# A change to a kernel

A Trainium2 kernel in raw Bass. Each change is traced through the code before it is run; then its result is given, and at the end why.

## The inputs

From the reference program:

~~~python
D_MODEL = 1024
BATCH = 1
SEQ = 128
DEPTH = 2
DEC_BATCH = 1
DEC_SEQ = 256
PAST_LEN = 128
GRID_W = 64
EPS = 1e-6
NEG_INF = -1e30
N_HEADS = 8
N_KV_HEADS = 2
GQA_GROUP = N_HEADS // N_KV_HEADS
HEAD_DIM = 64
ATTN_WIDTH = N_HEADS * HEAD_DIM
KV_WIDTH = N_KV_HEADS * HEAD_DIM
WINDOW = 128
BLOCK = 128
ROPE_THETA = 10000.0
SSD_HEADS = 8
SSD_HEADDIM = 64
SSD_WIDTH = SSD_HEADS * SSD_HEADDIM
SSD_GROUPS = 2
D_STATE = 64
BC_WIDTH = SSD_GROUPS * D_STATE
D_CONV = 5
CHUNK = 128
XBC_WIDTH = SSD_WIDTH + 2 * BC_WIDTH
MIX_WIDTH = ATTN_WIDTH + SSD_WIDTH
IN_WIDTH = ATTN_WIDTH + 2 * KV_WIDTH + XBC_WIDTH + SSD_WIDTH + 2 * SSD_HEADS
N_EXPERTS = 16
N_EXPERT_GROUPS = 4
EXPERTS_PER_GROUP = N_EXPERTS // N_EXPERT_GROUPS
TOP_K = 2
D_FF = 256
kernel_name = 'hybrid_diffusion_ssd_swa_moe_step'
~~~

The reference program's inputs, by name, type and shape:

~~~text
x_prompt: float32 [1, 128, 1024]
x_sample: float32 [1, 256, 1024]
cache_k: float32 [1, 2, 128, 2, 64]
cache_v: float32 [1, 2, 128, 2, 64]
state_ssm: float32 [1, 2, 2, 8, 64, 64]
c: float32 [1, 1024]
c_ctx: float32 [1024]
norm1_w: float32 [2, 1024]
norm2_w: float32 [2, 1024]
final_norm_w: float32 [1024]
w_ada: float32 [2, 1024, 6144]
b_ada: float32 [2, 6144]
w_in: float32 [2, 1024, 2064]
conv_w: float32 [2, 5, 768]
conv_b: float32 [2, 768]
attn_sink: float32 [2, 8]
dt_bias: float32 [2, 2, 8]
a_log: float32 [2, 2, 8]
d_skip: float32 [2, 8]
ssd_norm_w: float32 [2, 512]
w_out: float32 [2, 1024, 1024]
w_router: float32 [1024, 16]
router_bias: float32 [16]
w_gate: float32 [2, 16, 1024, 256]
w_up: float32 [2, 16, 1024, 256]
w_down: float32 [2, 16, 256, 1024]
~~~

## The kernel

This version passes the check below. Parts that the changes do not touch are left out, as marked.

~~~python
import concourse.bass as bass
from concourse import mybir
from contextlib import ExitStack
import numpy as np
P = 128
DM = 1024
KT = DM // P
DEPTH = 2
NT = 3
H = 8
HD = 64
KVH = 2
# ... lines 13 to 16 left out
XM = 6
# ... lines 18 to 77 left out
    last = []
# ... lines 79 to 103 left out
SCALE = HD ** -0.5
def hybrid_step(nc, x_prompt, x_sample, cache_k, cache_v, state_ssm, c, c_ctx, norm1_w, norm2_w,
# ... lines 106 to 113 left out
    with ctx:
        def sb(name, *shape):
            return ctx.enter_context(nc.sbuf_tensor(name, [P, *shape], fp32))
        def sem(name):
            return ctx.enter_context(nc.semaphore(name))
        ring = sb("ring", SLOTS, UNIT)
        x = sb("x", NT, DM)
        xn = sb("xn", NT, DM)
# ... lines 122 to 133 stand in the diff
        xdt = lambda d, t: xdt_at[2 * t + d]
        conv = sb("conv", XM, CONVW)
        gate_at = ((xpad[:, 0:DM], xpad[:, DM:2 * DM]),
# ... lines 137 to 150 stand in the diff
        fnw = xgT[:, 1, :]
        first_y = (xg[3], xpad[:, 0:DM], xpad[:, DM:2 * DM])
# ... lines 153 to 155 left out
        y_rows = qkv[:, :, :].rearrange("p t c -> p (t c)")[:, 0:2 * DM].rearrange("p (b c) -> p b c", b=2)
# ... lines 157 to 163 left out
        ident = sb("ident", P)
# ... lines 165 to 196 left out
        ckv = sb("ckv", 2, DEPTH, P)
# ... lines 198 to 201 left out
        epst = sb("epst", 4)
# ... lines 203 to 207 left out
        es = sb("es", NT, H)
        rs = sb("rs", NT, H)
        den = sb("den", NT, H)
# ... lines 211 to 248 left out
        bank = [ctx.enter_context(nc.psum_tensor(f"bank{i}", [P, 512], fp32)) for i in range(8)]
        landed = [sem(f"landed{i}") for i in range(SLOTS)]
        s_rows, s_x, s_small, s_state = sem("rows_landed"), sem("x_landed"), sem("small_landed"), sem("state_landed")
        s_snw, s_fnw = sem("snw_landed"), sem("fnw_landed")
        s_const = sem("consts_made")
        s_pool, s_dve = sem("pool_step"), sem("dve_step")
        s_zero, s_ctxs, s_order = sem("borders_zeroed"), sem("ctx_state_copied"), sem("expert_order_made")
        s_prmT, s_prm, s_a = sem("prm_transposed"), sem("prm_copied"), sem("a_made")
        s_ada, s_row, s_rowT, s_mod = (sem(n) for n in (
            "ada_mm", "ada_rows_copied", "ada_transposed", "mod_made"))
        s_ss, s_rstd, s_xn, s_tr, s_hA, s_hD = (sem(n) for n in (
            "sumsq_made", "rstd_made", "xn_made", "xn_transposed", "hT_by_act", "hT_by_dve"))
        s_amod = sem("amod_made")
        s_q, s_kv, s_xbc, s_z = sem("q_mm"), sem("kv_mm"), sem("xbc_mm"), sem("z_mm")
# ... lines 263 to 270 stand in the diff
        s_xtr, s_xtc, s_g, s_gm = sem("xs_transposed"), sem("xs_copied"), sem("g_mm"), sem("g_masked")
        s_xdt, s_xw, s_st, s_stc, s_snx = (sem(n) for n in (
            "xdt_made", "xw_made", "state_mm", "state_copied", "state_next"))
        s_sto, s_stoc, s_yoff, s_cdec, s_btw, s_dexp, s_scm, s_y = (sem(n) for n in (
            "state_out_transposed", "state_out_copied", "yoff_mm", "decay_sums", "between_made", "decay_exp",
            "decay_scores", "y_mm"))
        s_brows = sem("bada_rows_landed")
        s_yv, s_gss, s_grs, s_ssd = (sem(n) for n in (
# ... lines 279 to 286 stand in the diff
        o_gated = sem("over_gated")
        s_iota, s_sel, s_pos, s_oh, s_idm, s_idx, s_yidx = (sem(n) for n in (
            "iotas_made", "experts_chosen", "positions_mm", "selections_made", "slot_sums_mm",
            "slot_tokens_made", "result_rows_made"))
        s_bt, s_btc, s_h = sem("h_transposed_back"), sem("h_rows_copied"), sem("h_rows_stored")
        gathered = [sem(f"gathered{i}") for i in range(4)]
        s_tx, s_xgc, s_gu, s_sil, s_hid, s_th, s_htc, s_dn, s_yc = (sem(n) for n in (
            "xg_transposed", "xgT_copied", "gate_up_mm", "silu_done", "hid_made", "hid_transposed",
            "hidT_copied", "down_mm", "y_copied"))
        y_stored = [sem(f"y_stored{i}") for i in range(2)]
        combined = [sem(f"results_gathered{i}") for i in range(NT)]
        RESULT_STEPS = 11
        s_rounds, o_pass, o_step, o_rows, o_add, o_c, o_pos, o_sel, o_c0 = (sem(n) for n in (
            "rounds_counted", "over_passed", "over_step", "over_rows", "over_added", "over_results", "over_positions", "over_column", "over_ids_copied"))
        o_oh, o_idm, o_idx, o_w, o_g, o_tx, o_xgc, o_gu, o_sil, o_hid, o_th, o_htc, o_dn, o_yc, o_yst = (
            sem("over_" + n) for n in ("onehot", "ids_mm", "idx", "weights", "gathered", "xg_transposed",
                                       "xgT_copied", "gate_up_mm", "silu", "hid", "hid_transposed",
                                       "hidT_copied", "down_mm", "y_copied", "y_stored"))
        s_y_out, s_yst, s_out = sem("final_made"), sem("y_stored"), sem("stored")
        def slot(u):
            return ring[:, SLOT[u], :].rearrange("p (k n) -> p k n", k=KT)
# ... lines 308 to 311 left out
        def bc(v, w):
            return v.unsqueeze(2).broadcast_to([v.shape[0], v.shape[1], w])
        def rep(v, n):
            return v.unsqueeze(1).broadcast_to([v.shape[0], n, v.shape[1]])
        def heads(v, n=H):
            return v.rearrange("p (h c) -> p h c", h=n)
        def tile_at(t):
            return (0, 132, 260)[t]
        def grp(t):
# ... lines 321 to 334 stand in the diff
        norm_bank = lambda k, t: FIRST_BANK[t] if k == 0 else NORM_BANK[k % 2][t]
        BACK_BANK = ((3, 4), (0, 1), (5, 6))
# ... lines 337 to 340 left out
        list_of = lambda e: next(i for i, (a, b) in enumerate(LISTS) if a <= e < b)
        STORES = 2 + 4
        onesP = one[:, 0:1].broadcast_to([P, P])
        ones_b = one_b[:, 0:1].broadcast_to([P, P])
        F0, F1, F2, F3, F4 = 100, 450, 550, 650, 1000
# ... lines 346 to 352 left out
        def overflow(eng, l, step, start=None, stop=None, end=None, more=None):
# ... lines 354 to 369 left out
        def _(sp):
# ... lines 371 to 452 left out
            for t in range(NT):
                sp.wait_ge(s_y_out, t + 1)
                dst = y_prompt[0] if t == 0 else y_sample[0, (t - 1) * P:t * P, :]
                sp.dma_start(dst, xn[:, t, :]).then_inc(s_yst, 16)
# ... lines 457 to 459 left out
        def _(pool):
            n = [0]
            def step(ins):
                n[0] += 1
                ins.then_inc(s_pool, 1)
                pool.wait_ge(s_pool, n[0])
            pool.memset(ident[:, :], 0.0)
# ... lines 467 to 469 left out
            pool.memset(amask[:, :, :], 0.0)
            pool.memset(cpad[:, :], 0.0)
# ... lines 472 to 477 stand in the diff
            pool.iota(iota[:, CAP:CAP + 3], pattern=[[0, 3]], base=0, channel_multiplier=1)
            pool.iota(iota[:, CAP + 3:CAP + 6], pattern=[[P, 3]], base=-NT * P, channel_multiplier=0)
            pool.iota(iota[:, CAP + 6:CAP + 6 + E], pattern=[[CAP, E]], base=-1, channel_multiplier=0)
            at = {r: b * CAP + HALF * i for b, (p, part) in enumerate(BLOCKS) if RANK_AT[p]
                  for i, r in enumerate(RANK_AT[p][k] for k in part)}
# ... lines 483 to 485 left out
            pool.affine_select(out=earlier[:, :, :], in_=earlier[:, :, :], compare_op=ALU.is_gt, fill=0.0, base=0,
                               pattern=[[1, 4], [-1, 4]], channel_multiplier=0)
            pool.affine_select(out=ident[:, :], in_=ident[:, :], compare_op=ALU.not_equal, fill=1.0, base=0,
                               pattern=[[-1, P]], channel_multiplier=1)
            pool.affine_select(out=tri[:, 0, :], in_=tri[:, 0, :], compare_op=ALU.is_ge, fill=0.0, base=0,
# ... lines 491 to 517 left out
            def norm_rstd(k):
                l, w = k // 2, k % 2
                for t in range(NT):
# ... lines 521 to 530 left out
                    pool.tensor_tensor(rstd[:, k, t:t + 1], v, epst[:, 0:1], ALU.pow).then_inc(s_rstd, 1)
            for l in range(DEPTH):
# ... lines 533 to 551 left out
                for t in (1, 2):
# ... lines 553 to 556 left out
                    x1, x2 = v[:, :, 0:FREQ], v[:, :, FREQ:HD]
                    co, si = (rep(rope[:, i, t - 1, :], 10) for i in range(2))
                    x2s, x2c = (work[:, 2 * (t - 1) + i, 0:320].rearrange("p (h d) -> p h d", d=FREQ)
                                for i in range(2))
                    pool.tensor_tensor(o[:, :, 0:FREQ], x1, co, ALU.mult)
                    pool.tensor_tensor(o[:, :, FREQ:HD], x1, si, ALU.mult)
# ... lines 563 to 565 left out
                    pool.tensor_tensor(o[:, :, FREQ:HD], o[:, :, FREQ:HD], x2c, ALU.add).then_inc(s_rope, 1)
                if l == 0:
                    small_loads(later_small)
                def between_made(q):
# ... lines 570 to 579 stand in the diff
                    for d in range(2):
                        last = pool.tensor_tensor(heads(xdt(d, t)), heads(xs_tok[:, t, :]),
                                                  bc(dt[:, d, t, :], HD), ALU.mult)
                last.then_inc(s_xdt, 1)
                pool.wait_ge(s_xdt, l + 1)
                pool.wait_ge(s_ecs, l + 1)
# ... lines 586 to 591 stand in the diff
                for q in range(3, 2 * NT):
                    t, d = (q - 3) // 2, (q - 3) % 2
                    pool.wait_ge(s_cdec, 12 * l + 4 * t + d + 3)
                    between_made(q)
                for t in range(NT):
                    pool.wait_ge(s_gss, NT * l + t + 1)
                    step(pool.tensor_scalar(gss[:, t, :], gss[:, t, :], 1.0 / 256, EPS, ALU.mult, ALU.add))
                    pool.tensor_tensor(grs[:, t, :], gss[:, t, :], epst[:, 0:2], ALU.pow).then_inc(s_grs, 1)
# ... lines 600 to 638 left out
        def _(act):
# ... lines 640 to 652 left out
            act.activation(prm[:, 0:120], bank[0][:, 0:120], ACT.Copy).then_inc(s_prm, 1)
# ... lines 654 to 656 left out
            def ada_rows(i):
                act.wait_ge(s_ada, ADA_CUT[i])
                act.activation(ada_part, bank[ADA_BANK][:, :], ACT.Copy).then_inc(s_row, 1)
            def sumsq(k, t):
# ... lines 661 to 665 left out
                act.activation(xn[:, t, :], x[:, t, :], ACT.Square,
                               accum_out=ss[:, k, t:t + 1]).then_inc(s_ss, 1)
# ... lines 668 to 675 stand in the diff
                act.wait_ge(s_amod, k + 1)
                act.wait_ge(s_tr, 2 * NT * k + 2 * t + 1)
                for kt in range(KT // 2):
                    last = act.activation(hT[:, kt, t * P:(t + 1) * P],
                                          bank[norm_bank(k, t)[0]][:, kt * P:(kt + 1) * P], ACT.Identity,
# ... lines 681 to 687 stand in the diff
                act.activation(gate_cols[:, 0:n, :],
                               bank[ADA_BANK][0:2 * KT, 0:n * P].rearrange("r (n c) -> r n c", n=n),
                               ACT.Copy).then_inc(s_gtc, 1)
# ... lines 691 to 696 stand in the diff
                for w in range(2):
                    for g in range(2):
                        dma(gate_at[w][g], gate_dram[2 * l + w, g].rearrange("b c -> (b c)").partition_broadcast(P)
                            ).then_inc(s_gate[w], 16)
            for l in range(DEPTH):
# ... lines 702 to 707 left out
                for t in range(NT):
                    act.wait_ge(s_q, NT * l + t + 1)
                    act.activation(qkv[:, t, 0:AW].rearrange("p (j a d) -> p a j d", a=2, d=HD),
                                   bank[t][:, :].rearrange("p (a j d) -> p a j d", a=2, d=HD),
                                   ACT.Copy).then_inc(s_qc, 1)
                if l == 0:
                    act.wait_ge(s_small, 16 * SMALL[0])
                    act.activation(vec[:, :, 16:32], vec[:, :, 16:32], ACT.Exp).then_inc(s_a, 1)
                act.wait_ge(s_zero, l + 1)
                for m in range(XM):
                    act.wait_ge(s_xbc, XM * l + m + 1)
                    b = bank[(6 + m) % 8]
                    act.activation(xpd[:, m, 2:2 + P], b[:, 0:P], ACT.Copy)
                    act.activation(xpd[:, m, 134:390], b[:, P:3 * P], ACT.Copy).then_inc(s_xbcc, 1)
                    if m == 1:
                        act.wait_ge(s_dt1, 2 * l + 1)
                        act.activation(dtu[:, :, :, :], dtu[:, :, :, :], ACT.Exp, scale=-1.0).then_inc(s_dt2, 1)
# ... lines 725 to 727 left out
                for m in range(XM):
                    act.wait_ge(s_conv, XM * l + m + 1)
                    act.activation(conv[:, m, :], conv[:, m, :], ACT.Silu).then_inc(s_silu, 1)
                for t in range(NT):
                    act.wait_ge(s_z, NT * l + t + 1)
                    act.activation(mixed[:, t, 512:1024], bank[4 + t][:, :], ACT.Silu).then_inc(s_zc, 1)
                act.wait_ge(s_kvc, KV * l + KV_AT[0])
                dma(new_k[0, l].rearrange("s k d -> s (k d)"), qkv[:, 0, 512:640]).then_inc(s_out, 16)
                dma(new_v[0, l].rearrange("s k d -> s (k d)"), qkv[:, 0, 640:768]).then_inc(s_out, 16)
                for i in range(4):
                    act.wait_ge(s_qtr, 4 * l + i + 1)
                    if i < 3:
                        last = act.activation(qT[:, i, :, :].rearrange("p a b -> p (a b)"), bank[i][:, :], ACT.Copy)
                    else:
                        for a in range(2):
                            r = slice(HD * a, HD * (a + 1))
# ... lines 744 to 755 stand in the diff
                    act.wait_ge(s_xtr, 5 * l + i + 1)
                    dst = xs_tok[:, i, :] if i < NT else b_tok[:, :, :].rearrange("p t c -> p (t c)")
                    act.activation(dst, bank[i][:, 0:512 if i < NT else NT * P], ACT.Copy).then_inc(s_xtc, 1)
                act.wait_ge(s_xtr, 5 * l + 5)
                act.activation(init_st[:, :, :].rearrange("p d c -> p (d c)"), bank[4][:, :],
                               ACT.Copy).then_inc(s_stc, 1)
                act.wait_ge(s_cs, l + 1)
                act.activation(ecs[:, :, :, :], cs[:, :, :, :], ACT.Exp)
                act.activation(etot[:, :, :, :], tot[:, :, :, :], ACT.Exp)
                act.activation(wend[:, :, :, :], wend[:, :, :, :], ACT.Exp).then_inc(s_ecs, 1)
                act.wait_ge(s_sto, l + 1)
                act.activation(st_out, bank[2][:, :], ACT.Copy).then_inc(s_stoc, 1)
# ... lines 768 to 773 left out
                for k in range(12):
                    act.wait_ge(s_cdec, 12 * l + k + 1)
                    if k >= 2:
                        act.wait_ge(s_scm, 12 * l + k - 1)
# ... lines 778 to 787 stand in the diff
                    if t == 1:
                        modulated(k, 0)
                    sumsq_half(k, t, 1)
                def rows_copied(t):
                    for hf in range(2):
                        act.wait_ge(s_bt, 6 * l + 2 * t + hf + 1)
                        act.activation(xn[:, t, :].rearrange("p (k q) -> p k q", k=KT)[:, :, hf * HALF:(hf + 1) * HALF],
                                       bank[BACK_BANK[t][hf]][:, :].rearrange("p (q k) -> p k q", k=KT),
                                       ACT.Copy).then_inc(s_btc, 1)
                def rows_stored(t):
                    act.wait_ge(s_btc, 6 * l + 2 * t + 2)
                    dma(h_rows[t * P:(t + 1) * P, :], xn[:, t, :]).then_inc(s_h, 16)
# ... lines 800 to 804 left out
                act.activation(router_exp, logits, ACT.Exp, scale=-1.0).then_inc(s_re, 1)
# ... lines 806 to 811 left out
                def store(e, b):
                    act.wait_ge(s_dn, e + (NB * l + 1))
                    act.wait_ge(y_stored[b], 16 * (min(e // 2, stores_of(b)) + stores_of(b) * l + 1))
                    for hf in range(2):
                        act.activation(y_buf(e)[:, hf * 512:(hf + 1) * 512], bank[5 + hf][:, :],
                                       ACT.Copy).then_inc(s_yc, 1)
# ... lines 818 to 821 left out
                def weighted(t):
                    act.wait_ge(combined[t], 32 * (l + 1))
                    act.activation(acc[:, t, :], acc[:, t, :], ACT.Copy, scale=wt[:, 1, t:t + 1]).then_inc(s_w1, 1)
                act.wait_ge(s_tx, NB * l + 1)
                act.activation(xgT[:, 0, 512:1024], bank[4][:, :], ACT.Copy).then_inc(s_xgc, 1)
# ... lines 827 to 842 left out
                def again(e, q):
# ... lines 844 to 846 left out
                    for hf in range(2):
                        act.activation(over_rows[:, hf * 512:(hf + 1) * 512], bank[5 + hf][:, :],
                                       ACT.Copy).then_inc(o_yc, 1)
# ... lines 850 to 859 left out
        def _(dve):
            n = [0]
            def step(ins):
                n[0] += 1
                ins.then_inc(s_dve, 1)
                dve.wait_ge(s_dve, n[0])
# ... lines 866 to 902 left out
            def normed(k, t):
                dve.wait_ge(s_rstd, NT * k + t + 1)
                dve.tensor_scalar(xn[:, t, :], x[:, t, :], rstd[:, k, t:t + 1], None, ALU.mult).then_inc(s_xn, 1)
# ... lines 906 to 915 left out
            for l in range(DEPTH):
# ... lines 917 to 925 left out
                def key_value(t):
                    dve.wait_ge(s_kv, KV * l + KV_AT[t])
                    dve.tensor_copy(qkv[:, t, 512:768], bank[3 + t][:, 0:256]).then_inc(s_kvc, 1)
# ... lines 929 to 943 left out
                for m in range(XM):
                    dve.wait_ge(s_xbcc, XM * l + m + 1)
# ... lines 946 to 953 left out
                    ins.then_inc(s_conv, 1)
# ... lines 955 to 961 left out
                step(dve.reciprocal(dtv[:, :, :, :], dtv[:, :, :, :]))
# ... lines 963 to 969 left out
                ins.then_inc(s_da, 1)
                def masked(t, h):
# ... lines 972 to 978 stand in the diff
                def maxima(t):
                    dve.wait_ge(s_scc, 24 * l + 8 * (t + 1))
                    step(dve.scalar_tensor_tensor(out=mx[:, t, :], in0=mx[:, t, :], scalar=SCALE,
# ... lines 982 to 1008 stand in the diff
                dve.tensor_tensor(wend[:, :, :, :], tot[:, :, :, :], cs[:, :, :, :], ALU.subtract).then_inc(s_cs, 1)
                for d in range(2):
                    for g in range(2):
                        ins = dve.tensor_tensor(gm[:, d, :, g, :], heads(g_psum(g), NT),
# ... lines 1013 to 1018 left out
                for d, t in STATES[2:]:
                    for g in range(2):
                        r = slice(g * HD, (g + 1) * HD)
# ... lines 1022 to 1034 left out
                def finish(t):
# ... lines 1036 to 1057 left out
                    ins.then_inc(s_gss, 1)
# ... lines 1059 to 1064 left out
                    ins.then_inc(s_ssd, 1)
                dve.wait_ge(s_snw, 16 * (l + 1))
                for k in range(12):
                    decayed(k)
                    if k == 9:
# ... lines 1070 to 1078 stand in the diff
                        k = 2 * t + hf
                        dve.wait_ge(s_o, 6 * l + k + 1)
                        dve.tensor_tensor(work[:, k % 4, :], bank[k][:, :],
                                          gate_at[0][grp(t)][:, hf * 512:(hf + 1) * 512], ALU.mult).then_inc(s_oc, 1)
                        dve.wait_ge(s_oc, 6 * l + k + 1)
                        xx = x[:, t, hf * 512:(hf + 1) * 512]
                        dve.tensor_tensor(xx, xx, work[:, k % 4, :], ALU.add).then_inc(s_x1, 1)
# ... lines 1086 to 1257 left out
                def copy_rows(e, b):
                    dve.wait_ge(s_tx, e + (NB * l + 1))
                    for hf in range(2 if e else 1):
                        dve.tensor_copy(xgT[:, b, hf * 512:(hf + 1) * 512], bank[3 + hf][:, :]).then_inc(s_xgc, 1)
# ... lines 1262 to 1338 left out
                def late_added(t):
                    dve.wait_ge(s_add, NT * l + t + 1)
                    for hf in range(2):
                        cols = slice(hf * 512, (hf + 1) * 512)
# ... lines 1343 to 1381 left out
        def _(pe):
            mm, tr = pe.matmul, pe.transpose
# ... lines 1384 to 1388 left out
            tr(bank[0][:, 0:120], prm_rows[0:120, :], ident[0:120, 0:120]).then_inc(s_prmT, 1)
# ... lines 1390 to 1404 left out
            def fill(l, share):
                a, b = ADA_CUT[l:l + 2]
                ada(a + (b - a) * share // 1000)
# ... lines 1408 to 1417 left out
            def norm_transposes(k, t):
                if k == 0 and t == 0:
                    pe.wait_ge(s_prm, 1)
                if k % 2 and t == 1:
                    pe.wait_ge(s_oc, 2 * NT * (k // 2) + 2)
# ... lines 1423 to 1439 left out
            tr(bank[1][:, 0:96], bada_rows[0:96, :], ident[0:96, 0:96]).then_inc(s_prmT, 1)
# ... lines 1441 to 1446 left out
            for l in range(DEPTH):
                u = IN_AT[l]
                tok = lambda kt, t: hT[:, kt, t * P:(t + 1) * P]
# ... lines 1450 to 1491 left out
                for t in range(NT):
                    if t < 2:
                        pe.wait_ge(s_kvc, KV * l + KV_AT[t + 1])
                    else:
                        pe.wait_ge(s_xbcc, XM * l + 1)
# ... lines 1497 to 1501 left out
                pe.wait_ge(s_xbcc, XM * l + 2)
                fill(l, 20)
                for t in range(NT):
                    pe.wait_ge(s_xbcc, XM * l + t + 3)
# ... lines 1506 to 1515 left out
                pe.wait_ge(s_xbcc, XM * l + 6)
# ... lines 1517 to 1519 left out
                def scores(t, h):
                    k = 24 * l + 8 * t + h
                    if 8 * t + h >= 3:
                        pe.wait_ge(s_scc, k - 2)
                    keys = kz[:, h // 4, 3:4, :] if t == 0 else kz[:, h // 4, 0:3, :]
                    nk = P if t == 0 else 3 * P
                    mm(bank[(8 * t + h) % 3][:, 0:nk], qT[:, t, h % 4, :], keys.rearrange("p a c -> p (a c)"),
                       start=True, stop=True).then_inc(s_sc, 1)
                pe.wait_ge(s_qTc, 4 * (l + 1))
                pe.wait_ge(s_zc, NT * (l + 1))
                pe.wait_ge(s_xbcc, XM * (l + 1))
                fill(l, 100)
                for h in range(H):
# ... lines 1533 to 1567 stand in the diff
                    for m in range(4):
                        last = tr(bank[t][:, m * P:(m + 1) * P], conv[:, m, o:o + P], ident[:, :])
                    last.then_inc(s_xtr, 1)
                for t in range(NT):
                    o = tile_at(t)
                    last = tr(bank[3][:, t * P:(t + 1) * P], conv[:, 4, o:o + P], ident[:, :])
                last.then_inc(s_xtr, 1)
                pe.wait_ge(s_state, 64 * (l + 1))
                for d in range(2):
                    for jj in range(2):
                        i = 2 * d + jj
                        last = tr(bank[4][:, i * P:(i + 1) * P],
                                  st_in[:, d, jj, :, :].rearrange("p g n -> p (g n)"), ident[:, :])
                last.then_inc(s_xtr, 1)
                pe.wait_ge(s_da, l + 1)
                pe.wait_ge(s_attn, NT * (l + 1))
# ... lines 1584 to 1621 left out
                fill(l, F3)
                def decay_rows(k):
# ... lines 1624 to 1627 left out
                    pe.wait_ge(s_btw, 2 * NT * l + q + 1)
                    for h in range(4):
# ... lines 1630 to 1635 stand in the diff
                pe.wait_ge(s_xdt, l + 1)
                decay_rows(0)
                decay_rows(1)
                for p in range(6):
# ... lines 1640 to 1643 left out
                    if p < 4:
                        fill(l, F3 + (F4 - F3) * (p + 1) // 4)
                    elif p == 4:
                        ada_columns(l + 1)
                    else:
                        gate_rows(l)
# ... lines 1650 to 1655 stand in the diff
                        for d in range(2):
                            last = mm(bank[Y_BANK[t]][:, hh * HD:(hh + 1) * HD],
                                      scT[:, (2 * p + d) % 3, h * P:(h + 1) * P],
# ... lines 1659 to 1684 stand in the diff
                    pe.wait_ge(s_oc, 2 * NT * l + ROUTER_BANK[t] + 1)
                    if t == 2:
                        pe.wait_ge(s_rc, NT * l + 1)
                    for kt in range(KT):
                        q = kt % ADA_COLS
                        last = mm(bank[ROUTER_BANK[t]][ADA_TILE * q:ADA_TILE * (q + 1), t * P:(t + 1) * P], wr[:, kt, :],
                                  tok(kt, t), start=kt < ADA_COLS, stop=kt >= KT - ADA_COLS)
                    last.then_inc(s_r, 1)
                def routing_sum(t):
                    pe.wait_ge(s_rc, NT * l + t + 1)
                    last = mm(logits[:, t * E:(t + 1) * E], router_part[:, t, :], fold[:, 0:E], start=True, stop=True)
                    if t == NT - 1:
                        last.then_inc(s_ret, 1)
                def back(t):
                    norm_ready(k, t)
                    if t == 0:
                        pe.wait_ge(s_oc, 2 * NT * l + max(v for v in BACK_BANK[t]) + 1)
                    for hf in range(2):
                        for j in range(4):
                            last = tr(bank[BACK_BANK[t][hf]][:, j * P:(j + 1) * P], tok(4 * hf + j, t), ident[:, :])
                        last.then_inc(s_bt, 1)
# ... lines 1706 to 1711 stand in the diff
                norm_transposes(k, 1)
                routed(0)
# ... lines 1714 to 1854 left out
    row = (np.arange(tokens) // grid_w).astype(np.float32)
# ... lines 1856 to 1876 left out
    for i, shape in enumerate(_OUTS):
# ... lines 1878 to 1881 left out
~~~

## The check

Each version is built for the chip and then run in the instruction-level simulator with its race detector on. The run must end, and the outputs must be finite and agree with the reference within bounds. A version can fail by a data race, a semaphore race, a deadlock, NaN or inf, wrong values, a read of memory that it has not written, or a refusal by the build. The simulator fills memory that was never written with NaN and refuses most reads of bytes that still belong to an earlier tile.

## Change 1, to the kernel above

~~~diff
--- before.py
+++ after.py
@@ -122,12 +122,12 @@
         mixed = xn
         acc = xn
         hT = sb("hT", KT, NT * P)
-        probs = hT[:, :, :]
         qkv = sb("qkv", NT, 768)
         rot = sb("rot", 2, 640)
-        pT = rot[:, :, 0:NT * P]
         xpad = sb("xpad", XM * 512)
         xpd = xpad[:, 0:XM * PADW].rearrange("p (m w) -> p m w", m=XM)
+        probs = lambda t, h: (mixed[:, 1 + h // 4, h % 4 * P:(h % 4 + 1) * P] if t == 0 else
+                              (hT[:, h, :], xpad[:, h * NT * P:(h + 1) * NT * P])[t - 1])
         between = xpad[:, :].rearrange("p (b h c) -> p b h c", b=3, h=H)
         qkv_flat, rot_flat = qkv[:, :, :].rearrange("p t c -> p (t c)"), rot[:, :, :].rearrange("p a c -> p (a c)")
         xdt_at = [qkv_flat[:, i * 512:(i + 1) * 512] for i in range(4)] + [rot_flat[:, i * 512:(i + 1) * 512] for i in range(2)]
@@ -137,14 +137,15 @@
                    (xpad[:, 2 * DM:3 * DM], conv[:, :, :].rearrange("p m w -> p (m w)")[:, DM:2 * DM]))
         scT = conv[:, :, :].rearrange("p m w -> p (m w)")[:, 0:3 * 512].rearrange("p (n c) -> p n c", n=3)
         xs_tok = sb("xs_tok", NT, 512)
+        work = sb("work", 4, 512)
         b_tok = sb("b_tok", NT, P)
         ssd = hT[:, :, :].rearrange("p k c -> p (k c)")
         gm = ssd[:, 0:12 * P].rearrange("p (d t g c) -> p d t g c", d=2, t=NT, g=2)
         init_st, next_st, final_st = (ssd[:, 12 * P + i * 512:12 * P + (i + 1) * 512].rearrange("p (d c) -> p d c", d=2)
                              for i in range(3))
         qT = sb("qT", NT, 4, P)
+        pT = (qkv[:, :, 0:512], work[:, 0:NT, :])
         kz = xs_tok[:, :, :].rearrange("p t c -> p (t c)")[:, 0:2 * 4 * P].rearrange("p (a k c) -> p a k c", a=2, k=4)
-        work = sb("work", 4, 512)
         xg = [ssd[:, i * DM:(i + 1) * DM] for i in range(3)] + [
             rot[:, :, :].rearrange("p a c -> p (a c)")[:, 0:DM]]
         xgT = work[:, :, :].rearrange("p (b a) c -> p b (a c)", b=2)
@@ -263,8 +264,8 @@
         s_qc, s_kvc, s_xbcc, s_zc = (sem(n) for n in ("q_copied", "kv_copied", "xbc_copied", "z_silu"))
         s_rope, s_qtr, s_qTc, s_conv, s_silu = (sem(n) for n in (
             "rope_done", "q_transposed", "qT_copied", "conv_done", "xbc_silu"))
-        s_sc, s_scc, s_nm, s_exp, s_es, s_ptr, s_pTc, s_pv, s_attn = (sem(n) for n in (
-            "scores_mm", "scores_masked", "max_made", "exp_done", "sink_exp", "probs_transposed",
+        s_sc, s_scc, s_nm, s_exp, s_den, s_ptr, s_pTc, s_pv, s_attn = (sem(n) for n in (
+            "scores_mm", "scores_masked", "max_made", "exp_done", "denominators_made", "probs_transposed",
             "pT_copied", "pv_mm", "attn_done"))
         s_dt1, s_dt2, s_da, s_cs, s_ecs = (sem(n) for n in (
             "dt_abs", "dt_ln", "da_made", "cs_copied", "decays_made"))
@@ -279,8 +280,8 @@
             "y_skip_made", "gated_sumsq", "gated_rstd", "ssd_done"))
         s_gt, s_gtc, s_gst = sem("gate_transposed"), sem("gate_cols_copied"), sem("gate_rows_stored")
         s_gate = [sem(f"gates_landed{w}") for w in range(2)]
-        s_mt, s_mA, s_mD, s_o, s_oc, s_x1 = (sem(n) for n in (
-            "mixed_transposed", "mixT_by_act", "mixT_by_dve", "out_mm", "out_gated", "x_updated"))
+        s_mt, s_mA, s_o, s_oc, s_x1 = (sem(n) for n in (
+            "mixed_transposed", "mixT_copied", "out_mm", "out_gated", "x_updated"))
         s_r, s_rc, s_ret, s_re = (sem(n) for n in ("router_mm", "router_copied", "logits_mm", "router_exp"))
         s_add = sem("late_results_mm")
         s_w1, s_fin, s_xa = (sem(n) for n in ("second_weighted", "moe_gated", "moe_added"))
@@ -321,14 +322,14 @@
             return min(t, 1)
         STATES = ((0, 0), (1, 0), (0, 1), (1, 2))
         YOFF_BANK = (3, 4)
-        Y_BANK = (6, 5, 0)
+        Y_BANK = (6, 5, 6)
         logits = bank[7][:, 128:128 + NT * E]
         router_part = work[:, 2, 0:NT * P].rearrange("p (t c) -> p t c", t=NT)
         router_exp = work[:, 3, 0:NT * E]
         PV_BANK = (5, 6, 5)
         ADA_BANK = 7
-        MIX_BANK = (5, 6, 7, 1, 2, 0, 3, 4)
-        MIX_ACT = (0, 1, 2, 3, 5)
+        MIX_BANK = (0, 5, 6)
+        EXPS = 1 + 2 * H
         g_psum = lambda g: bank[5][:, 96:96 + NT * P] if g else bank[6][:, 0:NT * P]
         FIRST_BANK = ((0, 2), (3, 4), (5, 6))
         NORM_BANK = (((3, 4), (5, 6), (7, 3)), ((6, 7), (0, 1), (6, 7)))
@@ -472,6 +473,7 @@
             pool.memset(wr[:, :, :], 0.0)
             pool.memset(wdt[:, :, :, :], 0.0)
             pool.memset(epst[:, 0:NT], -0.5)
+            pool.memset(epst[:, NT:NT + 1], -1.0)
             step(pool.memset(one[:, :], 1.0))
             iota = work[:, 3, :].bitcast(i32)
             pool.iota(iota[:, 0:CAP], pattern=[[1, CAP]], base=1, channel_multiplier=0)
@@ -570,10 +572,13 @@
                     t, d = q // 2, q % 2
                     pool.tensor_tensor(between[:, q % 3, :, :], rep(strict[:, d, :], H), bc(da[:, d, t, :], P),
                                        ALU.mult).then_inc(s_btw, 1)
-                pool.wait_ge(s_da, l + 1)
-                pool.wait_ge(s_conv, XM * (l + 1))
-                for q in range(3):
-                    between_made(q)
+                for t in range(NT):
+                    for b in range(2):
+                        hs = slice(4 * b, 4 * b + 4)
+                        pool.wait_ge(s_exp, EXPS * (NT * l + t) + 5 + 4 * b)
+                        step(pool.tensor_tensor(den[:, t, hs], rs[:, t, hs], es[:, t, hs], ALU.add))
+                        pool.tensor_tensor(den[:, t, hs], den[:, t, hs], epst[:, NT:NT + 1].broadcast_to([P, 4]),
+                                           ALU.pow).then_inc(s_den, 1)
                 pool.wait_ge(s_out, 16 * (STORES * l + 2))
                 for t in range(NT):
                     pool.wait_ge(s_xtc, 4 * l + t + 1)
@@ -586,6 +591,8 @@
                 for k, (d, t) in enumerate(STATES):
                     pool.tensor_tensor(heads(work[:, k, :]), heads(xdt(d, t)),
                                        bc(wend[:, d, t, :], HD), ALU.mult).then_inc(s_xw, 1)
+                for q in range(3):
+                    between_made(q)
                 for t in range(NT):
                     pool.tensor_tensor(heads(xs_tok[:, t, :]), heads(xs_tok[:, t, :]), bc(vec[:, l, 32:40], HD),
                                        ALU.mult).then_inc(s_yv, 1)
@@ -668,8 +675,8 @@
             def sumsq_half(k, t, hf):
                 l, cols = k // 2, slice(hf * 512, (hf + 1) * 512)
                 act.wait_ge(s_x1, 2 * NT * l + 2 * t + hf + 1)
-                act.wait_ge(s_mt, KT * (l + 1))
-                act.activation(xn[:, t, cols], x[:, t, cols], ACT.Square,
+                act.wait_ge(s_mt, NT * l + t + 1)
+                act.activation(xn[:, t, 512 - 512 * hf:1024 - 512 * hf], x[:, t, cols], ACT.Square,
                                accum_out=(ss if hf else ss_half)[:, k if hf else l, t:t + 1]).then_inc(s_ss, 1)
             def modulated(k, t):
                 l, w = k // 2, k % 2
@@ -681,7 +688,7 @@
                                           bias=modT[:, l, 24 * w + kt, grp(t):grp(t) + 1],
                                           scale=amod[:, k, kt, grp(t):grp(t) + 1])
                 last.then_inc(s_hA, 1)
-            def gates(l):
+            def gates_stored(l):
                 n = len(GATES[l])
                 k = 2 * DEPTH - 1 if l else 0
                 act.wait_ge(s_gt, l + 1)
@@ -691,6 +698,7 @@
                 act.wait_ge(s_gtc, l + 1)
                 for g in range(2):
                     dma(gate_dram[k:k + n, g].rearrange("n b c -> b n c"), gate_cols[g::2, 0:n, :]).then_inc(s_gst, 16)
+            def gates_loaded(l):
                 act.wait_ge(s_out, 16 * STORES * (l + 1))
                 act.wait_ge(s_y, 6 * (l + 1))
                 act.wait_ge(s_gst, 32 * (l + 1))
@@ -744,12 +752,15 @@
                             last = act.activation(kz[r, a, :, :].rearrange("p k c -> p (k c)"), bank[i][r, :], ACT.Copy)
                     last.then_inc(s_qTc, 1)
                 for t in range(NT):
-                    nk = P if t == 0 else 3 * P
                     act.wait_ge(s_nm, NT * l + t + 1)
+                    act.activation(es[:, t, :], es[:, t, :], ACT.Exp).then_inc(s_exp, 1)
                     for h in range(H):
-                        act.activation(probs[:, h, 0:nk], probs[:, h, 0:nk], ACT.Exp, scale=SCALE,
+                        act.activation(probs(t, h), probs(t, h), ACT.Exp, scale=SCALE,
                                        bias=nm[:, t, h:h + 1], accum_out=rs[:, t, h:h + 1]).then_inc(s_exp, 1)
-                    act.activation(es[:, t, :], es[:, t, :], ACT.Exp).then_inc(s_es, 1)
+                    for h in range(H):
+                        act.wait_ge(s_den, 2 * (NT * l + t) + h // 4 + 1)
+                        act.activation(probs(t, h), probs(t, h), ACT.Copy,
+                                       scale=den[:, t, h:h + 1]).then_inc(s_exp, 1)
                 act.wait_ge(s_attn, NT * (l + 1))
                 dma(snw, ssd_norm_w[l].partition_broadcast(P)).then_inc(s_snw, 16)
                 for i in range(4):
@@ -778,10 +789,13 @@
                     act.activation(work[:, k % 2, :], bank[1 + k % 2][:, :], ACT.Exp).then_inc(s_dexp, 1)
                     if k == 8:
                         ada_rows(l + 1)
-                gates(l)
-                for kt in MIX_ACT:
-                    act.wait_ge(s_mt, KT * l + kt + 1)
-                    act.activation(hT[:, kt, :], bank[MIX_BANK[kt]][:, 0:3 * P], ACT.Copy).then_inc(s_mA, 1)
+                gates_stored(l)
+                for t in range(NT):
+                    if t == 2:
+                        gates_loaded(l)
+                    act.wait_ge(s_mt, NT * l + t + 1)
+                    act.activation(hT[:, 4:8, t * P:(t + 1) * P],
+                                   bank[MIX_BANK[t]][:, :].rearrange("p (k c) -> p k c", k=4), ACT.Copy).then_inc(s_mA, 1)
                 k = 2 * l + 1
                 for t in range(NT):
                     sumsq_half(k, t, 0)
@@ -972,7 +986,7 @@
                     k = 24 * l + 8 * t + h
                     nk, m0 = ((P, 2), (3 * P, 2), (3 * P, 0))[t]
                     dve.wait_ge(s_sc, k + 1)
-                    dve.tensor_tensor_reduce(out=probs[:, h, 0:nk], in0=bank[(8 * t + h) % 3][:, 0:nk],
+                    dve.tensor_tensor_reduce(out=probs(t, h), in0=bank[(8 * t + h) % 3][:, 0:nk],
                                              in1=amask[:, m0:m0 + nk // P, :].rearrange("p a b -> p (a b)"),
                                              scale=1.0, scalar=2 * NEG, op0=ALU.add, op1=ALU.max,
                                              accum_out=mx[:, t, h:h + 1]).then_inc(s_scc, 1)
@@ -982,27 +996,34 @@
                                                   in1=vec[:, l, 40:48], op0=ALU.mult, op1=ALU.max))
                     dve.tensor_tensor(es[:, t, :], vec[:, l, 40:48], mx[:, t, :], ALU.subtract)
                     dve.tensor_scalar(nm[:, t, :], mx[:, t, :], -1.0, None, ALU.mult).then_inc(s_nm, 1)
+                def copied(t, h):
+                    n = 1 if t == 0 else 3
+                    dve.wait_ge(s_ptr, 24 * l + 8 * t + h + 1)
+                    if t:
+                        dve.wait_ge(s_pv, 2 * (NT * l + t - 1) + h // 4 + 1)
+                    dve.tensor_copy(pT[h // 4][:, 0:n, h % 4 * P:(h % 4 + 1) * P],
+                                    bank[3 + h % 2][:, 0:n * P].rearrange("p (a q) -> p a q", a=n)).then_inc(s_pTc, 1)
+                def attended(t):
+                    dve.wait_ge(s_pv, 2 * (NT * l + t + 1))
+                    dve.tensor_copy(mixed[:, t, 0:512], bank[PV_BANK[t]][:, :]).then_inc(s_attn, 1)
                 for h in range(H):
                     masked(0, h)
                 maxima(0)
                 for t in range(NT):
-                    nk = P if t == 0 else 3 * P
+                    if t == 2:
+                        attended(1)
                     for h in range(H):
-                        k = 24 * l + 8 * t + h
-                        dve.wait_ge(s_ptr, k + 1)
-                        if k >= 2:
-                            dve.wait_ge(s_pv, k - 1)
-                        dve.tensor_copy(pT[:, h % 2, 0:nk], bank[3 + h % 2][:, 0:nk]).then_inc(s_pTc, 1)
                         if t + 1 < NT:
                             masked(t + 1, h)
+                        if t == 1 and h == 2:
+                            attended(0)
+                        if h >= 4:
+                            copied(t, h - 4)
                     if t + 1 < NT:
                         maxima(t + 1)
-                    dve.wait_ge(s_es, NT * l + t + 1)
-                    step(dve.tensor_tensor(den[:, t, :], rs[:, t, :], es[:, t, :], ALU.add))
-                    step(dve.reciprocal(den[:, t, :], den[:, t, :]))
-                    dve.wait_ge(s_pv, 24 * l + 8 * (t + 1))
-                    dve.tensor_tensor(heads(mixed[:, t, 0:512]), heads(bank[PV_BANK[t]][:, :]),
-                                      bc(den[:, t, :], HD), ALU.mult).then_inc(s_attn, 1)
+                    for h in range(4, H):
+                        copied(t, h)
+                attended(2)
                 dve.wait_ge(s_g, l + 1)
                 dve.tensor_copy(flat(cs), bank[5][:, 0:48])
                 step(dve.tensor_copy(flat(tot), bank[5][:, 48:96]))
@@ -1070,9 +1091,6 @@
                         modulation(l + 1)
                     if k in (5, 9, 11):
                         finish((k - 5) // 3)
-                for kt in sorted(set(range(KT)) - set(MIX_ACT)):
-                    dve.wait_ge(s_mt, KT * l + kt + 1)
-                    dve.tensor_copy(hT[:, kt, :], bank[MIX_BANK[kt]][:, 0:3 * P]).then_inc(s_mD, 1)
                 dve.wait_ge(s_gate[0], 32 * (l + 1))
                 def gated(t):
                     for hf in range(2):
@@ -1533,35 +1551,44 @@
                     scores(0, h)
                 def turned(t, h):
                     k = 24 * l + 8 * t + h
-                    pe.wait_ge(s_exp, k + 1)
+                    pe.wait_ge(s_exp, EXPS * (NT * l + t) + 1 + H + h + 1)
                     if 8 * t + h >= 2:
                         pe.wait_ge(s_pTc, k - 1)
                     for a in range(1 if t == 0 else 3):
-                        last = tr(bank[3 + h % 2][:, a * P:(a + 1) * P], probs[:, h, a * P:(a + 1) * P],
+                        last = tr(bank[3 + h % 2][:, a * P:(a + 1) * P], probs(t, h)[:, a * P:(a + 1) * P],
                                   ident[:, :])
                     last.then_inc(s_ptr, 1)
-                turned(0, 0)
-                for t in range(NT):
-                    parts = 1 if t == 0 else 3
+                def values(t, g):
+                    pe.wait_ge(s_pTc, 24 * l + 8 * t + 4 * g + 4)
+                    if t == 2 and g == 0:
+                        pe.wait_ge(s_attn, NT * l + 1)
+                    vals = (qkv[:, 0, 640:768],) if t == 0 else (ckv[:, 1, l, :], qkv[:, 1, 640:768], qkv[:, 2, 640:768])
+                    for a, v in enumerate(vals):
+                        for odd in range(2):
+                            last = mm(bank[PV_BANK[t]][odd * HD:(odd + 1) * HD, 2 * g * P:2 * (g + 1) * P].rearrange(
+                                          "p (j q) -> p j q", j=2),
+                                      v[:, g * HD:(g + 1) * HD],
+                                      pT[g][:, a, :].rearrange("p (j i q) -> p i j q", j=2, i=2)[:, odd],
+                                      start=a == 0, stop=a == len(vals) - 1)
+                    last.then_inc(s_pv, 1)
+                for t in range(NT):
+                    if t == 2:
+                        values(1, 1)
                     for h in range(H):
-                        k = 24 * l + 8 * t + h
                         if t + 1 < NT:
                             scores(t + 1, h)
-                        if h == H - 1:
-                            fill(l, F0 + (F1 - F0) * (t + 1) // 3)
-                        if 8 * t + h + 1 < NT * H:
-                            turned(t + (h + 1) // H, (h + 1) % H)
+                        if t == 1 and h == 1:
+                            values(0, 1)
+                        if h >= 4:
+                            turned(t, h - 4)
                         fill(l, F0 + (F1 - F0) * t // 3 + (F1 - F0) * (h + 1) // 36)
-                        pe.wait_ge(s_pTc, k + 1)
-                        if t == 2 and h == 0:
-                            pe.wait_ge(s_attn, NT * l + 1)
-                        kv = HD * (h // 4)
-                        vals = (qkv[:, 0, 640:768],) if t == 0 else (ckv[:, 1, l, :], qkv[:, 1, 640:768],
-                                                                     qkv[:, 2, 640:768])
-                        for a in range(parts):
-                            last = mm(bank[PV_BANK[t]][:, h * HD:(h + 1) * HD], pT[:, h % 2, a * P:(a + 1) * P],
-                                      vals[a][:, kv:kv + HD], start=a == 0, stop=a == parts - 1)
-                        last.then_inc(s_pv, 1)
+                    turned(t, 4)
+                    turned(t, 5)
+                    values(t, 0)
+                    turned(t, 6)
+                    turned(t, 7)
+                    fill(l, F0 + (F1 - F0) * (t + 1) // 3)
+                values(2, 1)
                 pe.wait_ge(s_silu, XM * (l + 1))
                 for t in range(NT):
                     o = tile_at(t)
@@ -1630,6 +1657,12 @@
                         last = mm(bank[1 + k % 2][:, h * P:(h + 1) * P], between[:, q % 3, 4 * g + h, :], tri[:, d, :],
                                   start=True, stop=True)
                     last.then_inc(s_cdec, 1)
+                def mixed_transposes(t):
+                    pe.wait_ge(s_ssd, NT * l + t + 1)
+                    for j in range(4):
+                        last = tr(bank[MIX_BANK[t]][:, j * P:(j + 1) * P], mixed[:, t, 512 + j * P:512 + (j + 1) * P],
+                                  ident[:, :])
+                    last.then_inc(s_mt, 1)
                 pe.wait_ge(s_stoc, l + 1)
                 pe.wait_ge(s_snx, l + 1)
                 pe.wait_ge(s_gm, l + 1)
@@ -1650,6 +1683,10 @@
                     if p == 5:
                         pe.wait_ge(s_gss, NT * l + 2)
                         from_states(2)
+                        mixed_transposes(0)
+                        mixed_transposes(1)
+                    if p == 4:
+                        pe.wait_ge(s_gss, NT * l + 1)
                     pe.wait_ge(s_scm, 12 * l + 2 * p + 2)
                     for h in range(4):
                         hh = 4 * g + h
@@ -1659,26 +1696,17 @@
                                       xdt(d, t)[:, hh * HD:(hh + 1) * HD], start=d == 0, stop=d == 1)
                     last.then_inc(s_y, 1)
                 pe.wait_ge(s_dexp, 12 * (l + 1))
-                pe.wait_ge(s_ssd, NT * l + 2)
-                for kt in range(KT):
-                    if MIX_BANK[kt] == ADA_BANK:
-                        pe.wait_ge(s_gtc, l + 1)
-                    if kt == KT // 2:
-                        pe.wait_ge(s_ssd, NT * (l + 1))
-                    for t in range(NT):
-                        last = tr(bank[MIX_BANK[kt]][:, t * P:(t + 1) * P], mixed[:, t, kt * P:(kt + 1) * P],
-                                  ident[:, :])
-                    last.then_inc(s_mt, 1)
-                pe.wait_ge(s_mA, len(MIX_ACT) * (l + 1))
-                pe.wait_ge(s_mD, (KT - len(MIX_ACT)) * (l + 1))
+                pe.wait_ge(s_mA, NT * l + 1)
                 k = 2 * l + 1
                 def projected(t):
                     for hf in range(2):
                         if t == 0:
                             arrived(u + hf)
                         for kt in range(KT):
-                            last = mm(bank[2 * t + hf][:, :], tok(kt, t), slot(u + hf)[:, kt, :],
-                                      start=kt == 0, stop=kt == KT - 1)
+                            if kt == 4:
+                                pe.wait_ge(s_mA, NT * l + t + 1)
+                            last = mm(bank[2 * t + hf][:, :], mixed[:, t, kt * P:(kt + 1) * P] if kt < 4 else tok(kt, t),
+                                      slot(u + hf)[:, kt, :], start=kt == 0, stop=kt == KT - 1)
                         last.then_inc(s_o, 1)
                 def routed(t):
                     norm_ready(k, t)
@@ -1706,6 +1734,7 @@
                 if l == 0:
                     pe.wait_ge(s_small, 16 * sum(SMALL))
                 projected(0)
+                mixed_transposes(2)
                 projected(1)
                 norm_transposes(k, 0)
                 projected(2)
~~~

### Trace

1. Inventory of the diff, in order.
- `probs` becomes a function: t=0 in `mixed[:, 1..2, 0:512]`, t=1 in `hT[:, h, :]`, t=2 in `xpad`. `pT` leaves `rot` for `qkv[:, :, 0:512]` and `work[:, 0:3, :]`.
- `s_es` and `s_mD` go; `s_den` comes.
- `Y_BANK` (6,5,6); `MIX_BANK` (0,5,6); `EXPS` 17.
- `epst` column 3 is set to -1.
- Pool makes `den` by pow; `between_made(0..2)` moves behind the `s_xw` block.
- `sumsq_half` swaps its junk half and waits `s_mt` per t. `gates` is split.
- ACT rescales probs, then copies only `hT[:, 4:8]`.
- DVE: `copied`/`attended`, no division, no `s_mD` copies.
- PE: `values` writes PV transposed; `mixed_transposes` runs per tile; `projected` reads `mixed` for kt<4.

2. Shapes of `values`. The stationary operand is `v[:, g*HD:...]`, [128,64]; the moving operand is `pT[g][:, a, :]` viewed as j,i,q with i=odd, [128,2,128]; the output is 64 partitions at 0 or 64, 256 fp32 columns at 256g, inside one bank. Head h=4g+2j+odd lands at partition odd*64+d, column block 2g+j. Feature h*64+d is (2g+j)*128+odd*64+d, so block kt of `mixed[:, t, kt*P:...]` is [feature, token], the layout `tok(kt,t)` has. The values are already normalised because probs carry `den`. Layout holds.

3. Accumulation bits. Does `start` for g=1 spoil g=0? The Trainium skill's PSUM page says `first_mm` clears bits over the bank times the written quadrants, not data. Odd 0 uses quadrants 0-1, odd 1 uses 2-3, so their interleaved groups are independent. g=0 of a tile stops before its g=1 starts (`values(t, 0)` comes before `values(t, 1)`). Nothing is lost.

4. Softmax counts. ACT per t: es 1, eight Exp (2..9), eight Copy (10..17). Pool waits 5 and 9 above 17*(3l+t): es plus four, then eight. ACT's Copy waits `s_den` 2*(3l+t)+h//4+1. The in-place read-after-write on ACT is thus ordered through Pool. PE waits base+1+8+h+1: 10 for h=0, 17 for h=7. Exact. `den` add is a `step`, so the pow sees it. `epst` has 4 columns and index 3 is written by the new memset, followed by `step(pool.memset(one...))`. The pow form is already on Pool in `rstd`.

5. Attention interleave, run by hand for deadlock at l=0.
- PE t=0: scores(1,0..4), turned(0,0), scores(1,5), turned(0,1), up to turned(0,3), then turned 4, 5, values(0,0), turned 6, 7. DVE: masked(1,0..4), copied(0,0), masked(1,5)... copied(0,3), maxima(1), copied(0,4..7). scores(1,7) needs masked(1,4): done. turned(0,5) needs copied(0,3): in reach.
- t=1: scores(2,0), scores(2,1), values(0,1), which waits `s_pTc` 8, reachable. DVE attended(0), after masked(2,2), needs `s_pv` 2; scores(2,2) follows values(0,1) on PE. copied(1,0) needs `s_pv` 1, copied(1,4) needs 2.
- t=2: PE values(1,1) needs copied(1,7); DVE attended(1) needs `s_pv` 4. values(2,0) needs `s_attn` 1. copied(2,4) needs `s_pv` 4. values(2,1) needs `s_pTc` 24. The counts all close without a cycle.

6. Reuse of the bytes in attention. Is `qkv[:, :, 0:512]` still wanted as q? scores wait `s_qTc` 4*(l+1), after all q transposes, and the first copied waits `s_ptr`, later on PE. V sits at 640:768, keys at 512:640, both untouched. Pool's rope scratch in `work` precedes `s_rope`. The transposes of `mixed` as `xn` precede `s_sc`. `attended(1)` overwrites probs(0,0..3) after `s_ptr` for t=0.
For `xpad`, DVE convolved it before masked(2,h). Pool's `between_made` dropped its `s_da` and `s_conv` waits. It now follows `pool.wait_ge(s_ecs, l + 1)`, which comes through `s_cs` on DVE after attended(2), hence after PE's last read of probs(2,h) and after `da`. Those same waits cover `xw` over `pT[1]`.

7. Banks in attention. values(2,0) reuses bank 5 behind `s_attn` 3l+1. Banks 3/4: turned waits `s_pTc` k-1, so copy k-2 is done. The conv transposes into banks 0-3 and the `st_in` transposes into bank 4 follow values(2,1), which waits every copy. Clean.

8. `Y_BANK` 6 twice. At p=4 PE waits `s_gss` 3l+1, that is finish(0), which DVE runs after decayed(5). That needs products of p≤1, already issued. The bodies of `decay_rows` and `finish` are partly unprinted; the `s_gss` increment closes the part before line 1059. No cycle in the printed lines.

9. Mixed transposes. At p=5 bank 0 is free because the xs copies and the context-state copy (`s_ctxs`) are long done and y no longer uses it; bank 5 held Y(1), and `s_gss` 3l+2 with `s_ssd` 3l+2 follows it. finish(1) is at k=9, so it needs no product of p=5. Tile 2 goes to bank 6 after `s_ssd` 3l+3.
ACT's copy writes `hT[:, 4:8]`, columns 1536 to 3072 of `ssd`: init, next and final states. PE has issued from_states(2) before these transposes, and matmuls complete in program order, so `s_mt` covers those reads; DVE's are under `s_ssd`. `gm` is columns 0 to 1536, not touched.
The `s_out` wait now comes after the first two copies. Where `st_out` lies is not printed; `hT` is filled by `gm` and three states.

10. Projection. projected(0) writes bank 0 after `pe.wait_ge(s_mA, NT * l + 1)` and bank 1 after `s_dexp` 12(l+1). projected(1) writes banks 2 and 3; bank 3's yoff reader is behind `s_ssd` 3l+3 in mixed_transposes(2). projected(2) writes bank 5, read by ACT's copy t=1, and projected(1) waited `s_mA` 3l+2. Does `norm_transposes(k, 0)` into banks 6 and 7 race the t=2 copy or the gate columns, whose `s_gtc` wait is gone? Its input needs `s_ss` from ACT's sumsq, later on ACT than both copies (line 904's `s_rstd` wait stands between).
Does ACT stall at `gates_loaded`? It waits `s_y` 6, incremented before projected(0); then `s_mt` 3, after projected(0), which needs only `s_mA` 1. No cycle.

11. `sumsq_half`. hf=0 writes `xn[:, t, 512:1024]` while projected(t) hf=1 may still read `mixed[:, t, 0:512]`: disjoint. The upper half was read by mixed_transposes(t), and `act.wait_ge(s_mt, NT * l + t + 1)` closes it. hf=1 writes the lower half after `s_x1` of hf=1, hence after both products. The half swap is exactly what this needs.

12. Weighing. No fault follows from the printed lines. The riskiest new access is the early junk write into `xn`, which aliases `mixed` while PE projects; the `s_mt` wait and the swapped columns close it. Second is probs t=2 in `xpad` against `between`, closed by `s_ecs`. Residual risk is in unprinted places: `st_out`, `snw`, `ada_part`, `st_in`. The forecast is a pass.

Verdict before the run: it passes the check (chance of passing: 77 in 100).

### Result

The version passed the check. It also gave the right result on a Trainium2 chip.

## Why change 1 passed

A near version failed with a data race:

~~~text
RaceCondition: Single-core race (core 0)
READ(hT) without proper synchronization with prior op WRITE(hT) which is DVE instruction #97, but this READ is only synchronized with DVE instructions through #96.
Prior Instruction I-2593 : DVE TENSOR_TENSOR_REDUCE_ADD_MAX wait:S[scores_mm]>=9 out=[dt.float32@hT_set:[[3072, 128], [1, 384]], dt.float32@mx_set+8:[[24, 128], [1, 1]]] in=[dt.float32@bank2_set:[[512, 128], [1, 384]], dt.float32@amask_set+256:[[640, 128], [1, 384]], -2000000000000000000000000000000, 1] isa_opcode=174 verify=True op_name=TENSOR_TENSOR_REDUCE_ADD_MAX rd1_en=True subdim=0 shape=CustomDveShape.TTSS imm2=0.0 row=1 perf_max=0 stateful=False 
[cut]
~~~

From that version to this one (the hunks that bear on the fault; 3 others are left out):

~~~diff
--- before.py
+++ after.py
@@ -123,9 +123,10 @@
         acc = xn
         hT = sb("hT", KT, NT * P)
-        probs = hT[:, :, :]
         qkv = sb("qkv", NT, 768)
         rot = sb("rot", 2, 640)
         xpad = sb("xpad", XM * 512)
         xpd = xpad[:, 0:XM * PADW].rearrange("p (m w) -> p m w", m=XM)
+        probs = lambda t, h: (mixed[:, 1 + h // 4, h % 4 * P:(h % 4 + 1) * P] if t == 0 else
+                              (hT[:, h, :], xpad[:, h * NT * P:(h + 1) * NT * P])[t - 1])
         between = xpad[:, :].rearrange("p (b h c) -> p b h c", b=3, h=H)
         qkv_flat, rot_flat = qkv[:, :, :].rearrange("p t c -> p (t c)"), rot[:, :, :].rearrange("p a c -> p (a c)")
@@ -754,13 +753,12 @@
                     last.then_inc(s_qTc, 1)
                 for t in range(NT):
-                    nk = P if t == 0 else 3 * P
                     act.wait_ge(s_nm, NT * l + t + 1)
                     act.activation(es[:, t, :], es[:, t, :], ACT.Exp).then_inc(s_exp, 1)
                     for h in range(H):
-                        act.activation(probs[:, h, 0:nk], probs[:, h, 0:nk], ACT.Exp, scale=SCALE,
+                        act.activation(probs(t, h), probs(t, h), ACT.Exp, scale=SCALE,
                                        bias=nm[:, t, h:h + 1], accum_out=rs[:, t, h:h + 1]).then_inc(s_exp, 1)
                     for h in range(H):
                         act.wait_ge(s_den, 2 * (NT * l + t) + h // 4 + 1)
-                        act.activation(probs[:, h, 0:nk], probs[:, h, 0:nk], ACT.Copy,
+                        act.activation(probs(t, h), probs(t, h), ACT.Copy,
                                        scale=den[:, t, h:h + 1]).then_inc(s_exp, 1)
                 act.wait_ge(s_attn, NT * (l + 1))
@@ -989,5 +987,5 @@
                     nk, m0 = ((P, 2), (3 * P, 2), (3 * P, 0))[t]
                     dve.wait_ge(s_sc, k + 1)
-                    dve.tensor_tensor_reduce(out=probs[:, h, 0:nk], in0=bank[(8 * t + h) % 3][:, 0:nk],
+                    dve.tensor_tensor_reduce(out=probs(t, h), in0=bank[(8 * t + h) % 3][:, 0:nk],
                                              in1=amask[:, m0:m0 + nk // P, :].rearrange("p a b -> p (a b)"),
                                              scale=1.0, scalar=2 * NEG, op0=ALU.add, op1=ALU.max,
@@ -1558,5 +1556,5 @@
                         pe.wait_ge(s_pTc, k - 1)
                     for a in range(1 if t == 0 else 3):
-                        last = tr(bank[3 + h % 2][:, a * P:(a + 1) * P], probs[:, h, a * P:(a + 1) * P],
+                        last = tr(bank[3 + h % 2][:, a * P:(a + 1) * P], probs(t, h)[:, a * P:(a + 1) * P],
                                   ident[:, :])
                     last.then_inc(s_ptr, 1)
~~~

The change moves `masked(t + 1, h)` ahead of `copied(t, h - 4)` on DVE. Before it, `masked(t + 1, h)` followed `dve.wait_ge(s_ptr, k + 1)`, so PE had already read tile t's head h; that protected the shared `probs = hT[:, :, :]`. Now `masked(1, 0)` to `masked(1, 4)` run before `copied(0, 0)`, and `masked` waits only for `s_sc`.

Safety comes from the `probs` lambda: t=0 lies in `mixed`, t=1 in `hT`, t=2 in `xpad`, so the early write touches no unread probabilities.

The near version kept the shared `hT`. Its message names I-2593, waiting `scores_mm>=9` and writing 384 columns of `hT` from head 0: that is `masked(1, 0)`. The reader is cut off. "Through #96" fits the preceding `nm` write, which increments `s_nm`; so the reader is likely ACT's Exp or Copy of head 0 of tile 0. Neither is ordered against the overwrite. PE's `turned(0, 0)` does not fit: `scores(1, 3)`, earlier on PE, waits for `s_scc` 9, which is `masked(1, 0)`, so that transpose is ordered after the overwrite and would read the wrong scores.

The rule is from message and code: a read must be ordered against a later-issued overwrite of its bytes. The new homes are held by `s_pv` before `attended(1)`, and by `s_ecs` before `between_made`. The near version on a chip: not run.

The trace in hindsight. The forecast was right, but its deciding reason is only partly stated. Step 5 lists "masked(1,0..4), copied(0,0)", the order that makes one shared buffer unsafe, yet treats it as a deadlock matter only. Step 6 checks what each new home overwrites. No step says that tile t+1's scores would destroy tile t's unread probabilities without the split, and step 12 ranks the `xn` junk write first.

Steps 8, 9 and 10 rest partly on left-out lines of `finish`, `decay_rows` and the yoff reads; the pass, also on a chip, leaves no fault there seen in this run.

To carry over. When a software pipeline issues the next tile's write before the current tile's last read, check that the two tiles have separate bytes or that a wait restores the order, and then check every alias of the new bytes.
